# A change to a kernel

A Trainium2 kernel in raw Bass. Each change is traced through the code before it is run; then its result is given, and at the end why.

## The inputs

From the reference program:

~~~python
D_MODEL = 1024
BATCH = 1
SEQ = 512
DEPTH = 2
GRID_W = 64
CTX_LEN = 256
N_EVEN = (DEPTH + 1) // 2
N_ODD = DEPTH // 2
HEAD_DIM = 64
ATTN_HEADS = (D_MODEL // 2) // HEAD_DIM
ATTN_KV_HEADS = ATTN_HEADS // 4
ATTN_GROUP = ATTN_HEADS // ATTN_KV_HEADS
WINDOW = 128
ATTN_BLOCK = 128
ROPE_BASE = 10000.0
HGRN_EXPAND = 128
HGRN_WIDTH = D_MODEL // 2
HGRN_HEADS = HGRN_WIDTH // HGRN_EXPAND
HGRN_DK = HGRN_EXPAND
HGRN_DV = HGRN_EXPAND
CHUNK = 64
RET_HEADS = 4
RET_DK = D_MODEL // RET_HEADS
RET_DV = 2 * RET_DK
RET_BASE = 10000.0
FFN_HIDDEN = -(-8 * D_MODEL // (3 * 256)) * 256
A_Q = ATTN_HEADS * HEAD_DIM
A_KV = ATTN_KV_HEADS * HEAD_DIM
EVEN_PARTS = (('a_q', A_Q), ('a_k', A_KV), ('a_v', A_KV), ('b_q', HGRN_WIDTH), ('b_ff', HGRN_WIDTH),
              ('b_fb', HGRN_WIDTH), ('b_i', HGRN_WIDTH), ('b_g', HGRN_WIDTH))
EVEN_IN = A_Q + 2 * A_KV + 5 * HGRN_WIDTH
EVEN_OUT = A_Q + HGRN_HEADS * HGRN_DV
ODD_OUT = RET_HEADS * RET_DV
EPS = 1e-6
def setup_inputs(seed=0):
    out = dict(first_inputs(seed))
    for name, value in second_inputs(seed + 1).items():
        if name != "x":
            out[name + "_2"] = value
    return out
def setup_inputs(seed=0):
    import zlib
    import numpy as np
    out = dict(_drawn_inputs(seed))
    spreads = {}
    factors = {'norm_g': 3.002,
     'attn_qk_norm_g': 8.0,
     'attn_sink': 8.0,
     'hgrn_out_norm_g': 8.0,
     'hgrn_lb': 8.0,
     'conv_dw_b_2': 11.458,
     'conv_ln_b_2': 20.404,
     'diff_lambda_k2_2': 11.322,
     'post_mix_w_2': 4.056,
     'pre_mlp_w_2': 3.759,
     'post_mlp_w_2': 4.194,
     'conv_ln_w_2': 7.074,
     'diff_lambda_k1_2': 3.797,
     'diff_subln_w_2': 5.852,
     'delta_norm_w_2': 8.0}
    for name, (base, spread) in spreads.items():
        noise = np.random.default_rng([zlib.crc32(name.encode()), seed]).standard_normal(out[name].shape)
        drawn = base * np.exp(spread * noise) if base else spread * noise
        out[name] = jnp.asarray(drawn.astype(out[name].dtype))
    for name, factor in factors.items():
        out[name] = (out[name] * factor).astype(out[name].dtype)
    return out
~~~

## The kernel

This version passes the check below. Parts that the changes do not touch are left out, as marked.

~~~python
from contextlib import ExitStack
import math
import numpy as np
import concourse.bass as bass
from concourse import mybir
ALU = mybir.AluOpType
ACT = mybir.ActivationFunctionType
AXX = mybir.AxisListType.X
F32 = mybir.dt.float32
F32R = mybir.dt.float32r
F16, BF16 = mybir.dt.float16, mybir.dt.bfloat16
U32 = mybir.dt.uint32
P = 128
D = 1024
KD = D // P
CTX, SEQ = 256, 512
T = CTX + SEQ
# ... lines 18 to 22 left out
HD = 64
CH = 64
# ... lines 25 to 69 left out
DIFF_DIM, DIFF_STACK = 32, 96
SLOPES = [2.0 ** -2, 2.0 ** -4, 2.0 ** -6, 2.0 ** -8, 2.0 ** -1, 2.0 ** -3]
def constants():
# ... lines 73 to 90 left out
    same = p[:, None] // CH == p[None, :] // CH
# ... lines 92 to 96 left out
    for h in range(ODD_H):
        gf, gb = lg[h], lg[ODD_H - 1 - h]
        d = np.arange(7 * P)[None, :] - p[:, None] - 3 * P
        w = np.where(d >= 0, np.exp(gf * np.maximum(d, 0)), 0) + np.where(d <= 0, np.exp(gb * np.maximum(-d, 0)), 0)
        d = np.arange(5 * P)[None, :] - p[:, None] - P
        wc = np.exp(gf * (d + CTX)) + np.exp(gb * (SEQ - d))
        c[f"ret{h}"] = np.concatenate([w, wc], 1) * ODD_DK ** -0.5
    c["spread"] = (p[:, None] == 2 * (np.arange(6 * P)[None, :] // P) + np.arange(6 * P)[None, :] % P // HD) * 1.0
# ... lines 105 to 112 stand in the diff
        c[n] = np.asarray(c[n])
        at[n] = (off, c[n].shape[1])
        off += c[n].shape[1]
    table = np.concatenate([c[n].astype(np.int32).view(np.float32) if n.startswith("tri_") else
                            c[n].astype(np.float32) for n in names], 1)
# ... lines 118 to 120 left out
class Chain:
    def __init__(self, eng, sem):
        self.eng, self.sem, self.n = eng, sem, 0
    def __call__(self, ins):
        ins.then_inc(self.sem, 1)
        self.n += 1
        return self.n
    def wait(self, n=None):
# ... lines 129 to 137 left out
class Core:
# ... lines 139 to 141 left out
        def at_word(name, first, end, dtype=F32):
# ... lines 143 to 150 left out
        self.ps = nc.alloc_psum_tensor("banks", [P, 8, 512], F32)
# ... lines 152 to 154 left out
        self.at = at
        self.sets = [[nc.alloc_semaphore(f"stage{r}_{n}") for n in range(SET)] for r in range(3)]
        self.stages = 0
    def sb(self, first, width, rows=P):
# ... lines 159 to 171 left out
    def ident(self):
        return self.sb(IDENT0, P)
# ... lines 174 to 185 left out
        for _ in range(n):
# ... lines 187 to 199 left out
class Dense:
    def __init__(self, core, w, rhs, k_tiles, groups, col, segs, finish, split=False, widths=None):
        self.core, self.rhs, self.groups, self.col, self.segs, self.finish = core, rhs, groups, col, segs, finish
# ... lines 203 to 209 left out
        self.base, self.retired, self.started, self.third, self.packed = None, False, 0, False, False
        self.idle = self.begun = self.flip = self.shift = self.lead = 0
    def width(self, g):
        return self.widths.get(g, GW)
    def load(self, sp, i, u):
        core, C = self.core, len(self.chunks)
# ... lines 216 to 219 left out
        src = self.w[:, a:b, cols:cols + wd] if isinstance(cols, int) else self.w[:, a:b, bass.ds(cols, wd)]
        s = u % SLOTS
        sp.dma_start(core.slot(s)[:, 0:b - a, 0:wd], src).then_inc(core.ring_ready[s], 16)
# ... lines 223 to 250 left out
    def run(self, name, after=None, before=None, side=None):
        core, nc, C, B, G, K = self.core, self.core.nc, len(self.chunks), self.body, self.groups, self.K
# ... lines 253 to 266 left out
        if before is not None:
            before.take(sems[11:11 + early])
            finish.before = before
        if finish.SEMS:
            finish.take(sems[11 + early:11 + early + finish.SEMS])
        if side is not None:
            side.take(sems[11 + early + finish.SEMS:11 + early + finish.SEMS + beside], free=[even_free, odd_free])
# ... lines 274 to 281 left out
        lo, width = min(s[0] for s in self.segs), sum(s[1] for s in self.segs)
# ... lines 283 to 312 left out
        def splitter(eng, weights, tiles, halves_done, tiles_done, first, second, next_halves, extra=None):
# ... lines 314 to 370 left out
        with nc.Block() as block:
# ... lines 372 to 533 left out
            def _(act):
# ... lines 535 to 567 left out
                first, second = (before.scalar_first, before.scalar) if before is not None else (None, None)
# ... lines 569 to 571 left out
            def _(dve):
# ... lines 573 to 590 left out
                def next_halves(dve):
                    dve.wait_ge(next_high, 1)
                    ins = after.first_low(dve)
                    if lead:
                        ins.then_inc(next_low, 1)
                    for k in range(tiles_ahead):
                        dve.wait_ge(tile_high, k + 1)
                        ins = after.tile_low(dve, k)
# ... lines 599 to 603 left out
                first, second = (before.vector_first, before.vector) if before is not None else (None, None)
# ... lines 605 to 622 left out
class ResidualSum(Finish):
    SEMS = 2
    def __init__(self, core, nc, gate, segs, home):
# ... lines 626 to 633 left out
        def vector(dve, g, j, f, banks, free, gates):
            for n, (s, sw) in enumerate(segs):
                x = core.stream((g * 2 + f) * T + s, sw)
                ins = nc.vector.scalar_tensor_tensor(out=x, in0=banks[n], scalar=core.col(gate + (g * 2 + f) * 2 + n),
# ... lines 638 to 645 left out
    def take(self, sems):
        self.sq_done, self.added = sems
# ... lines 648 to 703 left out
class Swiglu(Finish):
    def __init__(self, core, nc, dst, segs):
        self.releases = (1, 0)
        def tile(g, j, f):
            return dst + ((g - j % 2) + f) * T
        def scalar(act, g, j, f, banks, half, free, done):
            for n, (lo, w) in enumerate(segs):
                ins = nc.scalar.activation(core.sb(tile(g, j, f) + lo, w), banks[n], ACT.Silu)
            ins.then_inc(free, 1)
        def vector(dve, g, j, f, banks, free, gates):
            dve.wait_ge(gates, g + f + 2)
            for n, (lo, w) in enumerate(segs):
                o = core.sb(tile(g, j, f) + lo, w)
                ins = nc.vector.tensor_tensor(o, o, banks[n], ALU.mult)
# ... lines 718 to 721 left out
def opening_stage(core, nc, a, x_in, ctx_in, home, following):
    at = lambda t, r, n, c0=0, cw=P: core.sb(T0 + t * P + c0, cw)[r:r + n]
# ... lines 724 to 755 left out
    with nc.Block() as block:
# ... lines 757 to 769 left out
        def _(pe):
# ... lines 771 to 778 left out
            def turn(g):
                pe.wait_ge(rows_copied, g + 1)
                if g >= 2:
                    pe.wait_ge(bias_added, g - 1)
                for q in range(4):
                    mm = nc.tensor.transpose(turned_bank(g)[:, 2 * q:2 * q + 2], row(g)[:, q * P:(q + 1) * P],
                                             core.sb(IDENT0, 2, 2))
                mm.then_inc(mods_turned, 1)
# ... lines 787 to 811 left out
        def _(dve):
# ... lines 813 to 829 left out
            for h in range(6):
                rows = slice((h % 2) * HD, (h % 2 + 1) * HD)
# ... lines 832 to 875 left out
class Modulation:
# ... lines 877 to 879 left out
        self.core, self.nc, self.mod_w, self.first, self.groups = core, nc, mod_w, first, groups
        self.slots, self.sums, self.halves_at = slots, sums, halves_at
        self.before, self.opens = None, False
    def take(self, sems, free):
        self.in0, self.in1, self.step, self.reduced = sems
        self.ready = [self.in0, self.in1]
# ... lines 886 to 896 left out
    def load(self, sp, at):
        S = len(self.slots)
# ... lines 899 to 907 left out
    def vector(self, dve, at):
        core, nc = self.core, self.nc
        for m in self.halves(at):
            q, h = divmod(m, 2)
            S = len(self.slots)
# ... lines 913 to 915 left out
            for k in range(4):
                for n in range(2):
                    c = core.col(COND0 + 2 * (4 * h + k) + n)
                    op = self.OPS * m + 2 * k + n
                    if h == 0 and k == 0:
                        ins = nc.vector.tensor_scalar(self.sum(q, n), self.slot(m)[:, k], c, None, ALU.mult)
                    else:
                        dve.wait_ge(self.step, op - 1)
                        ins = nc.vector.scalar_tensor_tensor(out=self.sum(q, n), in0=self.slot(m)[:, k], scalar=c,
# ... lines 925 to 931 left out
        nc, core = self.nc, self.core
# ... lines 933 to 953 left out
        core, nc = self.core, self.nc
# ... lines 955 to 966 left out
        self.core, self.nc, self.mod = core, nc, mod
        mod.opens = True
        self.tiles = [core.u(t) for t in range(self.N)]
        first, tail = U0 + 24 * T, U0 + 26 * T
# ... lines 971 to 980 left out
    def take(self, sems, free):
        self.mod.take(sems[:4], free)
        (self.squared, self.square_used, self.rooted, self.rstd_done, self.table_in, self.spread, self.copied, self.scaled,
         self.tables_in, self.swapped_even, self.swapped_odd, self.turned, self.roped, self.kdup_in, self.v_turned, self.mask_in,
         self.std_cleared) = sems[4:]
        self.swapped = [self.swapped_even, self.swapped_odd]
        self.free = free
# ... lines 988 to 990 left out
        core = self.core
# ... lines 992 to 1020 left out
        core, nc = self.core, self.nc
# ... lines 1022 to 1053 left out
        core, nc = self.core, self.nc
# ... lines 1055 to 1060 left out
        core, nc = self.core, self.nc
# ... lines 1062 to 1081 left out
        core, nc = self.core, self.nc
# ... lines 1083 to 1096 left out
        core, nc = self.core, self.nc
# ... lines 1098 to 1115 left out
        self.core, self.wide, self.quarters = core, wide, 6 if wide else 4
# ... lines 1117 to 1146 left out
    def __init__(self, core, nc, segs, gain, shift, scale, home, own=False):
        self.core, self.nc, self.segs, self.gain, self.shift, self.scale = core, nc, segs, gain, shift, scale
# ... lines 1149 to 1151 left out
    def take(self, sems):
        (self.squared, self.square_used, self.summed, self.std_done, self.rstd_done, self.spread, self.gains,
         self.scaled, self.high, self.shifted, self.low, self.pool_low, self.spare) = sems
# ... lines 1155 to 1176 left out
        nc, core = self.nc, self.core
# ... lines 1178 to 1200 left out
        core, nc = self.core, self.nc
# ... lines 1202 to 1215 left out
        core = self.core
# ... lines 1217 to 1223 left out
        core, nc = self.core, self.nc
# ... lines 1225 to 1248 left out
    def __init__(self, core, nc, gain, home, post=None):
        self.core, self.nc, self.gain, self.home, self.post = core, nc, gain, home, post
        self.kept = core.sb(Y0, SEQ)
        self.paired = post is not None
    def take(self, sems):
        (self.y_summed, self.y_std, self.y_rstd, self.y_spread, self.scaled, self.moved, self.pool_moved, self.high,
         self.low, self.squared, self.sq_used, self.summed, self.std_done, self.rstd_done, self.spread,
         self.spread_kept) = sems
# ... lines 1257 to 1298 left out
        core, nc = self.core, self.nc
# ... lines 1300 to 1319 left out
        core = self.core
# ... lines 1321 to 1337 left out
        core, nc = self.core, self.nc
# ... lines 1339 to 1368 left out
    (summed, std_done, rstd_done, spread, scaled, moved, turned, copied, stored) = core.sems(9)
# ... lines 1370 to 1415 left out
def group_norm(core, nc, name, groups, ones, count, segs, eps, then=None, scratch=T0):
# ... lines 1417 to 1421 left out
    first = [sum(len(x) for x in groups[:g]) for g in range(len(groups) + 1)]
# ... lines 1423 to 1485 left out
def head_norm(core, nc, name, items, pairs, count, segs, eps, then=None, scratch=T0):
# ... lines 1487 to 1491 left out
    rows = reach + R
# ... lines 1493 to 1590 left out
    pt = [core.sb(T0 + 2560 + b * 1280, 1280) for b in range(2)]
# ... lines 1592 to 1601 left out
    def blocks(s):
        return len(keys(steps[s][1])[0]) + 2
# ... lines 1604 to 1648 left out
            def turn(g):
                s, b, w = chunks[g]
                pe.wait_ge(normalised_even, s + 1)
                if b + w > blocks(s):
                    pe.wait_ge(normalised_odd, s + 1)
                if g >= 2:
                    pe.wait_ge(turned_copied, g - 1)
                if g - 2 in hosted:
                    pe.wait_ge(out_done, hosted[g - 2] + 1)
                for j in range(w):
                    mm = nc.tensor.transpose(core.ps[:, turn_bank(g), j * P:(j + 1) * P],
                                             pr[s % 2][:, (b + j) * P:(b + j + 1) * P], core.ident())
                mm.then_inc(turned, 1)
# ... lines 1662 to 1751 left out
def gla_stage(core, nc, name):
# ... lines 1753 to 1760 left out
    S = core.sb(o, NCH * P); o += NCH * P
# ... lines 1762 to 1770 left out
    R = len(runs)
# ... lines 1772 to 1780 left out
    with nc.Block() as block:
# ... lines 1782 to 1787 left out
        def _(act):
            def logs(h):
                pair = lambda ap: ap.rearrange("p (d t) -> p d t", t=T)
                src = core.sb(U0 + 10 * T, 8 * T).rearrange("p (d h t) -> p d h t", d=2, t=T)[:, :, h]
                first = (T0, U0 + 18 * T, U0 + 4 * T, U0 + 20 * T)[h]
# ... lines 1793 to 1861 left out
        def _(dve):
# ... lines 1863 to 1885 left out
            def mask_scores(r):
# ... lines 1887 to 1890 left out
                for e in range(2):
                    part = slice(e * CH, (e + 1) * CH)
                    mask = TRI[d][part, e * CH:(e + 1) * CH].bitcast(U32).rearrange("p (o t) -> p o t", o=1)
                    ins = nc.vector.copy_predicated(
# ... lines 1895 to 1897 left out
            def states(r):
# ... lines 1899 to 1903 left out
                for n in range(1, NCH):
                    c = order[n - 1]
                    if n == 1:
                        ins = nc.vector.tensor_copy(S[:, P:2 * P], added(c))
                    else:
                        dve.wait_ge(states_done, r * (NCH - 1) + n - 1)
                        ins = nc.vector.scalar_tensor_tensor(out=S[:, n * P:(n + 1) * P], in0=S[:, (n - 1) * P:n * P],
# ... lines 1911 to 1934 left out
        def _(pe):
# ... lines 1936 to 1948 left out
            def turn(r):
                pe.wait_ge(kd_done, r + 1)
                for t in range(6):
                    mm = nc.tensor.transpose(turned[:, t * P:(t + 1) * P], KDC[r % 2][:, t * P:(t + 1) * P], core.ident())
                mm.then_inc(kd_turned, 1)
            def add(h, c, e):
                rows = slice(e * CH, (e + 1) * CH)
# ... lines 1956 to 1966 left out
            for r, (h, d) in enumerate(runs):
# ... lines 1968 to 1981 left out
                for c in range(6):
                    cc = slice(c * P, (c + 1) * P)
# ... lines 1984 to 1997 left out
    both = [(0, CTX), (CTX, SEQ)]
# ... lines 1999 to 2002 left out
class OddHeads(Dense):
# ... lines 2004 to 2013 left out
        core, s = self.core, u % SLOTS
        cols = self.col(0, u)
        sp.dma_start(core.slot(s)[:, 0:KD, 0:GW], self.w[:, 0:KD, cols:cols + GW]).then_inc(core.ring_ready[s], 16)
    def run_heads(self, out0, following, before):
        core, nc, N = self.core, self.core.nc, self.UNITS
# ... lines 2019 to 2046 left out
        spare = lambda n: core.sb(X0 + 2 * n * T, 2 * T).rearrange("p (a t) -> p a t", t=T)[:, :, 0:CTX]
        two = lambda ap: ap.rearrange("p (a t) -> p a t", t=CTX)
# ... lines 2049 to 2051 left out
        with nc.Block() as block:
# ... lines 2053 to 2231 left out
            def _(dve):
# ... lines 2233 to 2257 left out
                def values(u, i):
                    for n in range(3):
                        dve.wait_ge(v_high, v_at(u) + n + 1)
                        nc.vector.tensor_tensor(tokens(VL, n, i), halved(u, n), tokens(VH, n, i).bitcast(F32),
                                                ALU.subtract).then_inc(v_low, 1)
                def weigh(h, j):
                    dve.wait_ge(scored, 6 * h + j + 1)
                    w0 = 3 * P - (j - 2) * P if j >= 2 else 7 * P + P - j * P
                    nc.vector.tensor_tensor(sq[j % 2], two(s_bank(j)), two(W[:, w0:w0 + SEQ]), ALU.mult).then_inc(weighted, 1)
                def weigh_low(h, j):
                    dve.wait_ge(score_high, 6 * h + j + 1)
                    nc.vector.tensor_tensor(two(st(j, 1)), sq[j % 2], two(st(j, 0)).bitcast(F32), ALU.subtract).then_inc(score_low, 1)
# ... lines 2270 to 2277 left out
                def normalize(h):
# ... lines 2279 to 2281 left out
                    for e in range(4):
                        nc.vector.tensor_tensor(two(out(h, e)), two(out(h, e)), std, ALU.mult).then_inc(normed, 1)
# ... lines 2284 to 2355 left out
class Convolutions:
# ... lines 2357 to 2364 left out
        self.core, self.nc, self.l, self.a, self.pl = core, nc, l, a, pl
# ... lines 2366 to 2378 left out
    def take(self, sems, free):
        (self.table_in, self.pads, self.gated, self.glu, self.deep_first, self.deep_tap, self.short_first, self.short_tap,
         self.silu_done, self.squared, self.square_used, self.rooted, self.inverted, self.spread, self.scaled,
         self.ln_summed, self.centred, self.ln_squared, self.normed, self.gate_pe, self.gate_dve, self.gate_act) = sems
        self.free = free
    def evacuated(self, eng, t):
        at = IN2_ORDER.index(t // 2)
# ... lines 2386 to 2402 left out
        core, nc, l = self.core, self.nc, self.l
# ... lines 2404 to 2412 left out
        if at in self.SHORT:
# ... lines 2414 to 2469 left out
    def gate_vector(self, dve, at):
        core, nc, pl = self.core, self.nc, self.pl
# ... lines 2472 to 2487 left out
        if at == 11:
# ... lines 2489 to 2494 left out
            nc.vector.tensor_tensor(pl.ekd, core.ps[:, 4, 48:96], pl.gsum, ALU.subtract).then_inc(self.gate_dve, 1)
# ... lines 2496 to 2499 left out
        core, nc, l = self.core, self.nc, self.l
# ... lines 2501 to 2514 left out
        if at in self.SHORT:
# ... lines 2516 to 2529 left out
        for _ in range(self.DEEP.get(at, 0)):
# ... lines 2531 to 2559 left out
        core, nc = self.core, self.nc
# ... lines 2561 to 2607 left out
class DeltaPlan:
    def __init__(self, core):
        o = S0
        def take(w):
            nonlocal o
            o += w
# ... lines 2614 to 2626 stand in the diff
            self.run[-1].update({n: [take(512) for _ in range(3)] for n in ("at", "qg")})
            self.run[-1].update({n: [take(256), take(256)] for n in ("rv", "kd")})
        self.at = [take(SEQ), take(SEQ)]
        self.dist, k_high = take(7 * P), take(SEQ)
        self.lamv, self.lamp = take(4 * 32), take(2 * 32)
# ... lines 2632 to 2636 left out
        self.both = [u2(core, 2), u2(core, 3)]
# ... lines 2638 to 2640 left out
def mixer_stage(core, nc, a, l, pl):
    LV, H, DD = 7, 6, DIFF_DIM
    lam0 = 0.8 - 0.6 * math.exp(-0.3 * l)
    (prep_in, row_read, diff_done, low_done, high_done, e_ready, qg_done, at_exp, e_exp, betas_in, e_scaled, at_masked,
     s_ready, at_done, ops_done, u_ready, level_masked, pt_done, pt_copied, xu_done, u_done, u_turned, x_done, seen, rv_done,
     vn_sum, vn_copied, ds_done, s_done, o_done, o_copied,
     lam_s, tokens_turned, v_copied, stack_even, stack_odd, pair_high, pair_low, scored, maxed, exped, inverted, rescaled,
     subtracted, turned, turned_copied, weighted, out_done, chain_s, loads_in, kv_copied) = core.sems(51)
# ... lines 2649 to 2660 stand in the diff
    score_bank = lambda m: core.ps[:, 5 + m, :]
# ... lines 2662 to 2682 stand in the diff
        return range(4) if d == 0 else range(3, -1, -1)
    steps = [(h, i) for h in range(6) for i in range(4)]
    N = len(steps)
    slots = LV * (H + 1)
# ... lines 2687 to 2695 left out
    with nc.Block() as block:
        @block.sync
        def _(sp):
            sp.dma_start(pl.pairs, core.const("pairs")).then_inc(loads_in, 16)
# ... lines 2700 to 2702 left out
            for h in range(H):
# ... lines 2704 to 2708 left out
                for m in range(2):
                    mp = (2 * h + m) % 4
                    for n, (high, low) in enumerate(parts):
                        for place, src in enumerate(((low, high, high), (high, low, high))[n]):
                            sp.dma_start(pl.stack[h % 2][m][n][place * DD:(place + 1) * DD].bitcast(F32),
                                         src[mp * DD:(mp + 1) * DD]).then_inc(stack_in[h % 2], 16)
        @block.tensor
        def _(pe):
            def prepare(h, step):
# ... lines 2718 to 2724 left out
                else:
                    pe.wait_ge(s_ready, h + 1)
                for c in range(4):
                    if step < 2:
                        g = cols(pl.gsum, h, step)[:, c:c + 1].broadcast_to([P, P])
                        mm = nc.tensor.transpose(prep_bank[:, cc(c)], g, core.ident())
                    else:
                        mm = nc.tensor.matmul(prep_bank[:, cc(c)], k[hh, cc(c)], (k if step == 2 else q)[hh, cc(c)],
# ... lines 2733 to 2764 stand in the diff
                k = u2(core, 16 + h // 2)
                pe.wait_ge(s_done, 6 * h + 2 * n)
                for d in range(2):
                    c = order(d)[n]
                    mm = nc.tensor.matmul(seen_bank(d), k[hh, cc(c)], pl.run[d]["s"][hh, (n - 1) * HD:n * HD],
                                          start=True, stop=True)
# ... lines 2771 to 2777 stand in the diff
                for d in range(2):
                    R, c = pl.run[d], order(d)[n]
                    mm = nc.tensor.matmul(vn_bank(d), u_of(h, d, c), R["rv"][h % 2][:, ch(c)], start=True, stop=True)
# ... lines 2781 to 2888 left out
            core.hold(7, 14)
            for h in range(H + 1):
# ... lines 2891 to 2901 stand in the diff
                        core.hold(1, 3)
                    if h < H and lv:
# ... lines 2904 to 2909 left out
        def _(act):
            def row_exp(h, d):
                act.wait_ge(prep_in, 4 * h + d + 1)
                nc.scalar.activation(pl.run[d]["qg"][h % 3][half(h)], prep_bank[half(h)], ACT.Exp).then_inc(row_read, 1)
# ... lines 2914 to 2917 left out
            def decay_exp(h):
                e = pl.run[0]["d"]
                act.wait_ge(e_ready, h + 1)
                nc.scalar.activation(e, e, ACT.Exp, scale=-1.0).then_inc(e_exp, 1)
            def prepare(h, step):
                if step < 2:
                    row_exp(h, step)
                if step == 1:
                    low_exp(h, 0)
# ... lines 2927 to 2938 stand in the diff
                nc.scalar.activation(u2(core, 19 + h // 2)[hh], out_bank[hh], ACT.Copy).then_inc(o_copied, 1)
            def copy_kv(b):
                act.wait_ge(tokens_turned, 3 + b + 1)
                nc.scalar.activation(kv_at(b), c4(kv_bank(b)), ACT.Copy).then_inc(kv_copied, 1)
# ... lines 2943 to 2955 left out
            def rescale(s):
                act.wait_ge(inverted, s + 1)
                second = pl.pr[s % 2][:, SEQ:]
                nc.scalar.activation(second, second, ACT.Copy, scale=sc(s, 7, 1)).then_inc(rescaled, 1)
            def copy(s, part):
# ... lines 2961 to 2963 left out
                nc.scalar.activation(pl.at[s % 2][:, two(part)], turn_bank, ACT.Copy).then_inc(turned_copied, 1)
            def out(s):
                h, i = steps[s]
                act.wait_ge(weighted, s + 1)
                nc.scalar.activation(u2(core, 4 + h // 2)[half(h), cc(i)], weigh_bank(half(h)), ACT.Copy).then_inc(out_done, 1)
# ... lines 2969 to 2974 left out
            copy_kv(2)
            low_exp(0, 0)
            low_exp(0, 1)
            copy_kv(3)
            copy_kv(4)
            copy_kv(5)
            act.wait_ge(lam_s, 1)
            nc.scalar.activation(core.sb(GX0 + 32, 2), core.sb(GX0 + 32, 2), ACT.Exp).then_inc(lam_s, 1)
            exps(0)
            for t in range(slots):
                h, lv = divmod(t, LV)
# ... lines 2986 to 2994 stand in the diff
                    copy(step_at(t, 3), 0)
                if step_at(t, 4) is not None:
# ... lines 2997 to 3008 left out
        def _(pool):
            def betas(h, d):
                if h:
                    pool.wait_ge(e_scaled, h)
                nc.gpsimd.tensor_tensor(c4(pl.bm[d]), mat(pl.cum[1 - d]), bc(cols(pl.beta, h, d), P),
                                        ALU.mult).then_inc(betas_in, 1)
            def betas_sum(h):
                pool.wait_ge(betas_in, 3 * h + 2)
                nc.gpsimd.tensor_tensor(pl.bm[0], pl.bm[0], pl.bm[1], ALU.add).then_inc(betas_in, 1)
            def scale_decay(h):
                e = pl.run[0]["d"]
                pool.wait_ge(betas_in, 3 * h + 3)
                pool.wait_ge(e_exp, h + 1)
                nc.gpsimd.tensor_tensor(e, e, pl.bm[0], ALU.mult).then_inc(e_scaled, 1)
            def mask_at(h, d):
                at = pl.run[d]["at"][h % 3]
                pool.wait_ge(at_exp, 2 * h + d + 1)
                nc.gpsimd.tensor_tensor(c4(at), c4(at), mat(pl.cum[d]), ALU.mult).then_inc(at_masked, 1)
            def operands(h, d):
                R = pl.run[d]
# ... lines 3029 to 3032 left out
                if h >= 2:
                    pool.wait_ge(o_done, h - 1)
# ... lines 3035 to 3050 stand in the diff
            betas_sum(0)
            scale_decay(0)
            pool.wait_ge(loads_in, 96)
            for lv in range(2):
# ... lines 3055 to 3066 stand in the diff
                        if lv == 1:
# ... lines 3068 to 3079 left out
        def _(dve):
            chain = Chain(dve, chain_s)
            def split(t):
                for n in range(2):
                    dve.wait_ge(pair_high, 2 * t + n + 1)
                    x = tiles_of(n, t)
                    nc.vector.scalar_tensor_tensor(out=x.bitcast(F32R), in0=x, scalar=(core.col(QSCALE0 + t), 1.0)[n],
                                                   in1=pl.high[n].bitcast(F32), op0=ALU.mult,
                                                   op1=ALU.subtract).then_inc(pair_low, 1)
# ... lines 3089 to 3116 left out
            def subtract(s):
# ... lines 3118 to 3122 left out
            def differences(h, d):
                dve.wait_ge(row_read, 2 * h + d + 1)
                nc.vector.tensor_tensor(c4(pl.run[d]["d"]), c4(prep_bank), bc(cols(pl.gsum, h, d), P),
                                        ALU.subtract).then_inc(diff_done, 1)
            def low(h, d):
                R = pl.run[d]
                dve.wait_ge(diff_done, 2 * h + d + 1)
                nc.vector.tensor_scalar(R["at"][h % 3], R["d"], 0.0, None, ALU.min).then_inc(low_done, 1)
# ... lines 3131 to 3141 left out
            def key_gram(h):
                dve.wait_ge(e_scaled, h + 1)
                dve.wait_ge(prep_in, 4 * h + 3)
                nc.vector.tensor_tensor(pl.s[h % 2], pl.run[0]["d"], prep_bank, ALU.mult).then_inc(s_ready, 1)
            def query_gram(h):
                dve.wait_ge(prep_in, 4 * h + 4)
                for d in range(2):
                    at = pl.run[d]["at"][h % 3]
# ... lines 3150 to 3162 stand in the diff
                    R, c = pl.run[d], order(d)[n]
                    rv = R["rv"][h % 2][:, ch(c)]
# ... lines 3165 to 3167 left out
            def values(h, n):
                dve.wait_ge(vn_sum, 4 * h + n + 1)
                for d in range(2):
                    nc.vector.tensor_copy(pl.run[d]["vn"][:, ch(n)], vn_bank(d)).then_inc(vn_copied, 1)
# ... lines 3172 to 3198 left out
            split(0)
            key_gram(0)
            update(0, 0)
            dve.wait_ge(loads_in, 96)
            lambdas()
            top(0)
            lambdas_difference()
            query_gram(0)
            for d in range(2):
                queries(0, d)
            for t in range(slots):
                h, lv = divmod(t, LV)
# ... lines 3211 to 3258 left out
    pl = DeltaPlan(core)
# ... lines 3260 to 3283 left out
    table, at = constants()
    core = Core(nc, table, at)
    ctx_seg, lat_seg = (0, CTX), (CTX, SEQ)
    both, lat = [lat_seg, ctx_seg], [lat_seg]
# ... lines 3288 to 3311 left out
    even_in.packed = True
# ... lines 3313 to 3330 left out
    before = PlainNorm(core, nc, PV0 + ROW_PREMIX, narrow)
    for l in range(2):
        before = second_layer(core, nc, a, l, lat, plain, into[l], into[1] if l == 0 else None, narrow, before, y)
# ... lines 3334 to 3355 left out
~~~

## The check

Each version is built for the chip and then run in the instruction-level simulator with its race detector on. The run must end, and the outputs must be finite and agree with the reference within bounds. A version can fail by a data race, a semaphore race, a deadlock, NaN or inf, wrong values, a read of memory that it has not written, or a refusal by the build. The simulator fills memory that was never written with NaN and refuses most reads of bytes that still belong to an earlier tile. The race detector takes semaphore waits and drains, with what follows from them, as order. Queue order serves between TensorE's matmuls and transposes, except in the row-tile case below; on another engine it does not order a compute instruction's write after an earlier compute instruction's read, whatever the distance. It also counts as data races, when nothing orders them, two engines on one PSUM bank and 32-partition quadrant, reads included; two matmuls from different row tiles of one tiling mode into one bank and quadrant; and two Pool instructions in which different Q7 cores both read or both write the same 16 partitions, the cores being counted from each operand's start partition. A wait on an engine's compute instruction covers its earlier compute instructions. Most reads of SBUF or PSUM bytes last written under another tensor's name are refused, padding included.

## Change 1, to the kernel above

~~~diff
--- before.py
+++ after.py
@@ -105,8 +105,8 @@
     c["dist"] = np.abs(p[:, None] - (np.arange(7 * P)[None, :] - 3 * P)) * 1.0
     c["cum_fw"] = (p[:, None] <= p[None, :]) * 1.0
     c["cum_bw"] = (p[:, None] >= p[None, :]) * 1.0
-    blocks = [p // (1 << lv) for lv in range(7)]
-    c["pairs"] = np.concatenate([b[:, None] // 2 * 2 + 1 - b[:, None] % 2 == b[None, :] for b in blocks], 1) * 1.0
+    blocks = [np.arange(HD) // (1 << lv) for lv in range(6)]
+    c["pairs"] = np.tile(np.concatenate([b[:, None] // 2 * 2 + 1 - b[:, None] % 2 == b[None, :] for b in blocks], 1) * 1.0, (2, 1))
     names = list(c)
     at, off = {}, 0
     for n in names:
@@ -2614,13 +2614,17 @@
             return core.sb(o - w, w)
         self.kt, self.vt = take(4 * DELTA_W), take(4 * DELTA_W)
         self.cum = [core.sb(X0 + 6 * T + d * P, P) for d in range(2)]
-        self.pairs = take(7 * P)
+        self.pairs, self.unit = take(6 * HD), take(HD)
         self.beta, self.g, self.gsum, self.eg, self.ekd = [core.sb(X0 + 7 * T + n * 48, 48) for n in range(5)]
         self.gl, self.nbge, self.sp, self.r = [core.sb(M0 + n * 48, 48) for n in range(4)]
         self.dtb, self.al = core.sb(A0, 12), core.sb(LBV0, 12)
-        self.u, self.s = [take(1024) for _ in range(3)], [take(512), take(512)]
-        self.level = [take(512) for _ in range(3)]
-        self.x, self.pt, self.bm = take(512), take(512), [take(512), take(512)]
+        self.u, self.s = [take(1024), take(1024)], [take(512), take(512)]
+        self.same, self.mixed, self.spare = [], [], take(256)
+        for _ in range(2):
+            self.same.append(take(256))
+            self.mixed.append(take(256))
+        self.level = [take(256) for _ in range(3)]
+        self.x, self.pt, self.bm = take(256), take(256), [take(512), take(512)]
         self.run = []
         for _ in range(2):
             self.run.append({n: take(w) for n, w in (("d", 512), ("vn", 256), ("s", 256))})
@@ -2649,12 +2653,13 @@
     stack_in = (stack_even, stack_odd)
     c4 = lambda ap: ap.rearrange("p (c n) -> p c n", c=4)
     bc = lambda ap, w: ap.rearrange("p (c o) -> p c o", o=1).broadcast_to([P, 4, w])
-    mat = lambda ap, n=4: ap.rearrange("p (o n) -> p o n", o=1).broadcast_to([P, n, ap.shape[1]])
+    mat = lambda ap, n=4: ap.rearrange("p (o n) -> p o n", o=1).broadcast_to([ap.shape[0], n, ap.shape[1]])
     cols = lambda t, h, d: t.rearrange("p (c n) -> p c n", n=12)[:, :, d * 6 + h]
     cc = lambda c: slice(c * P, (c + 1) * P)
     ch = lambda c: slice(c * HD, (c + 1) * HD)
     two = lambda e: slice(e * 2 * P, (e + 1) * 2 * P)
-    level_bank, x_bank, prep_bank, out_bank = (core.ps[:, b, :] for b in range(4))
+    prep_bank, out_bank = core.ps[:, 2, :], core.ps[:, 3, :]
+    pairs_bank, products_bank, x_bank = core.ps[:, 0, 0:256], core.ps[:, 0, 256:512], core.ps[:, 1, 0:256]
     seen_bank = lambda d: core.ps[:, 4, d * HD:(d + 1) * HD]
     vn_bank = lambda d: core.ps[:, 4, P + d * HD:P + (d + 1) * HD]
     ds_bank = lambda d, hh: core.ps[hh, 4, 2 * P + d * HD:2 * P + (d + 1) * HD]
@@ -2662,21 +2667,39 @@
     turn_bank = core.ps[:, 7, 0:2 * P]
     weigh_bank = lambda hh: core.ps[hh, 7, 2 * P:3 * P]
     level_of = lambda h, lv: h * LV + lv
-    turn_of = lambda h, lv, e: 2 * (h * (LV - 1) + lv - 1) + e
-    def blocks(h, lv):
-        ap, b = pl.u[h % 3], 1 << lv
-        return bass.AP(tensor=ap.tensor, offset=ap.offset + 512, ap=[ap.ap[0], [2 * b, 512 // (2 * b)], [b - 512, 2], [1, b]])
-    def chunk_blocks(h, lv, c):
-        ap, b = pl.u[h % 3], 1 << lv
-        return bass.AP(tensor=ap.tensor, offset=ap.offset + c * P + 512,
-                       ap=[ap.ap[0], [2 * b, P // (2 * b)], [b - 512, 2], [1, b]])
-    def kept_blocks(lv):
-        ap, b = x_bank, 1 << lv
-        return bass.AP(tensor=ap.tensor, offset=ap.offset, ap=[ap.ap[0], [2 * b, P // b], [2 * P + b, 2], [1, b]])
-    def packed(ap, lv):
-        return ap.rearrange("p (n e b) -> p n e b", e=2, b=1 << lv)
+    masked_of = lambda h, lv: h * (LV - 1) + lv
+    moved_at = lambda h, lv: h * (2 * LV - 1) + 2 * lv + 1
+    done_at = lambda h, lv: h * (2 * LV - 1) + min(2 * lv + 2, 2 * LV - 1)
+    turned_at = lambda h, lv: h * (2 * LV - 3) + 2 * lv - 1
+    saved_at = lambda h, lv: h * (2 * LV - 3) + 2 * lv
+    unit_at = lambda h: 2 * h + 1 if h else 2
+    full_at = lambda h: min(2 * h + 4, 2 * H + 1)
+    c64 = lambda ap: ap.rearrange("p (c n) -> p c n", n=HD)
+    def width(lv):
+        return 32 if lv in (2, 3, 4) else HD
+    def tile(ap, lv, c, e):
+        w = width(lv)
+        first = c * HD + e * w % HD
+        return ap[e * w:(e + 1) * w, first:first + w]
+    def unit(lv, e):
+        w = width(lv)
+        return core.ident()[e * w:(e + 1) * w, e * w:(e + 1) * w]
+    def mixed(h, lv):
+        return pl.mixed[h % 2] if lv in (0, 1, 3, 5) else pl.spare
+    def mixed_next(h, lv):
+        return mixed(h, lv + 1) if lv else mixed(h, 0)
+    def moved(ap, lv):
+        if lv == 5:
+            return c64(ap)[:, :, 32:64]
+        b = 1 << lv
+        return ap.rearrange("p (n r) -> p n r", r=4 * b)[:, :, b:3 * b]
+    def stayed(ap, lv):
+        if lv == 5:
+            return c64(ap)[:, :, 0:32]
+        b = 1 << lv
+        return bass.AP(tensor=ap.tensor, offset=ap.offset, ap=[ap.ap[0], [4 * b, 256 // (4 * b)], [3 * b, 2], [1, b]])
     def u_of(h, d, c):
-        return pl.u[h % 3][:, d * 512 + c * P:d * 512 + (c + 1) * P]
+        return pl.u[h % 2][:, d * 512 + c * P:d * 512 + (c + 1) * P]
     def half(h):
         return slice((h % 2) * HD, (h % 2 + 1) * HD)
     def order(d):
@@ -2733,32 +2756,43 @@
                                               start=True, stop=True)
                 mm.then_inc(prep_in, 1)
             def pairs(h, lv):
-                m = level_of(h, lv)
-                pe.wait_ge(level_masked, m + 1)
-                if m:
-                    pe.wait_ge(u_done, m)
+                if lv < LV - 1:
+                    pe.wait_ge(level_masked, masked_of(h, lv) + 1)
+                if lv == 0:
+                    pe.wait_ge(u_ready, unit_at(h))
+                if level_of(h, lv):
+                    pe.wait_ge(u_done, done_at(h, lv - 1) if lv else done_at(h - 1, LV - 1))
                 for c in range(4):
-                    o, s = level_bank[:, cc(c)], pl.level[m % 3][:, cc(c)]
-                    if lv:
-                        mm = nc.tensor.matmul(packed(o, lv), s, chunk_blocks(h, lv, c), start=True, stop=True)
-                    else:
-                        mm = nc.tensor.transpose(o, s, core.ident())
+                    for e in range(P // width(lv)):
+                        if lv < LV - 1:
+                            o, b = tile(pairs_bank, lv, c, e), tile(mixed(h, lv), lv, c, e)
+                            sib = tile(pl.level[masked_of(h, lv) % 3], lv, c, e)
+                        else:
+                            o, b = tile(pairs_bank, lv, c, 1 - e), tile((mixed(h, lv), pl.same[h % 2])[e], lv, c, e)
+                            sib = pl.s[h % 2][e * HD:(e + 1) * HD, c * P + (1 - e) * HD:c * P + (2 - e) * HD]
+                        mm = nc.tensor.matmul(o, sib, b, start=True, stop=True)
                 mm.then_inc(pt_done, 1)
-            def turn(h, lv, e):
-                pe.wait_ge(u_done, level_of(h, lv))
-                if turn_of(h, lv, e) == 0:
+            def turn(h, lv):
+                if lv < LV - 1:
+                    pe.wait_ge(u_done, moved_at(h, lv - 1))
+                else:
+                    pe.wait_ge(u_done, done_at(h, lv - 1))
+                if level_of(h, lv) == 1:
                     pe.wait_ge(kv_copied, 6)
-                if turn_of(h, lv, e):
-                    pe.wait_ge(x_done, turn_of(h, lv, e))
-                for d in range(2):
-                    for n in range(2):
-                        mm = nc.tensor.transpose(x_bank[:, cc(2 * d + n)], u_of(h, d, 2 * e + n), core.ident())
+                else:
+                    pe.wait_ge(x_done, turned_at(h, lv - 1) if lv > 1 else turned_at(h - 1, LV - 1))
+                for c in range(4):
+                    for e in range(P // width(lv)):
+                        src = mixed(h, lv) if lv == LV - 1 and e else pl.same[h % 2]
+                        mm = nc.tensor.matmul(tile(x_bank, lv, c, e), tile(src, lv, c, e), unit(lv, e), start=True, stop=True)
                 mm.then_inc(u_turned, 1)
             def products(h, lv):
-                pe.wait_ge(pt_copied, h * (LV - 1) + lv)
-                pe.wait_ge(x_done, turn_of(h, lv, 1) + 1)
+                pe.wait_ge(pt_copied, masked_of(h, lv))
+                pe.wait_ge(x_done, turned_at(h, lv))
                 for c in range(4):
-                    mm = nc.tensor.matmul(level_bank[:, cc(c)], pl.x[:, cc(c)], pl.pt[:, cc(c)], start=True, stop=True)
+                    for e in range(P // width(lv)):
+                        mm = nc.tensor.matmul(tile(products_bank, lv, c, e), tile(pl.x, lv, c, e), tile(pl.pt, lv, c, e),
+                                              start=True, stop=True)
                 mm.then_inc(xu_done, 1)
             def states_seen(h, n):
                 hh = half(h)
@@ -2771,7 +2805,8 @@
                 mm.then_inc(seen, 1)
             def values(h, n):
                 if n == 0:
-                    pe.wait_ge(u_done, level_of(h, LV - 1) + 1)
+                    pe.wait_ge(u_done, done_at(h, LV - 1))
+                    pe.wait_ge(u_ready, full_at(h))
                     pe.wait_ge(ops_done, 2 * h + 2)
                 else:
                     pe.wait_ge(rv_done, 6 * h + 2 * n)
@@ -2891,11 +2926,9 @@
                 for lv in range(LV):
                     t = level_of(h, lv)
                     if h < H and lv:
-                        turn(h, lv, 0)
+                        turn(h, lv)
                     if h < H and t:
                         pairs(h, lv)
-                    if h < H and lv:
-                        turn(h, lv, 1)
                     before(h, lv)
                     attend(t, 0)
                     if h == H:
@@ -2927,12 +2960,17 @@
                 if step == 2:
                     decay_exp(h)
                     low_exp(h, 1)
-            def kept(h, lv, e):
-                act.wait_ge(u_turned, turn_of(h, lv, e) + 1)
-                nc.scalar.activation(packed(pl.x[:, two(e)], lv), kept_blocks(lv), ACT.Copy).then_inc(x_done, 1)
+            def turned_copy(h, lv):
+                act.wait_ge(u_turned, masked_of(h, lv))
+                nc.scalar.activation(pl.x, x_bank, ACT.Copy).then_inc(x_done, 1)
             def pairs_copy(h, lv):
                 act.wait_ge(pt_done, level_of(h, lv) + 1)
-                nc.scalar.activation(pl.pt, level_bank, ACT.Copy).then_inc(pt_copied, 1)
+                nc.scalar.activation(pl.pt, pairs_bank, ACT.Copy).then_inc(pt_copied, 1)
+            def save(h, lv):
+                act.wait_ge(u_done, done_at(h, lv - 1))
+                if lv == 1 and h:
+                    act.wait_ge(u_ready, full_at(h - 1))
+                nc.scalar.activation(moved(mixed_next(h, lv), lv), moved(pl.same[h % 2], lv), ACT.Copy).then_inc(x_done, 1)
             def outputs(h):
                 hh = half(h)
                 act.wait_ge(o_done, h + 1)
@@ -2986,9 +3024,10 @@
                 if step_at(t, 4) is not None:
                     copy(step_at(t, 4), 1)
                 if h < H and lv:
-                    kept(h, lv, 0)
+                    turned_copy(h, lv)
                     pairs_copy(h, lv)
-                    kept(h, lv, 1)
+                    if lv < LV - 1:
+                        save(h, lv)
                 if step_at(t, 2) is not None:
                     rescale(step_at(t, 2))
                 if step_at(t, 3) is not None:
@@ -3035,16 +3074,35 @@
                 nc.gpsimd.tensor_tensor(c4(R["rv"][h % 2]), vt, bc(cols(pl.beta, h, d), HD), ALU.mult)
                 nc.gpsimd.tensor_tensor(c4(R["kd"][h % 2]), kt, bc(cols(pl.ekd, h, d), HD), ALU.mult).then_inc(ops_done, 1)
             def identity(h):
-                nc.gpsimd.tensor_copy(pl.u[h % 3].rearrange("p (c n) -> p c n", n=P),
-                                      mat(core.ident(), 8)).then_inc(u_ready, 1)
+                pool.wait_ge(u_ready, 1)
+                for ap in (pl.same[h % 2], pl.mixed[h % 2]):
+                    ins = nc.gpsimd.tensor_copy(c64(ap), mat(pl.unit))
+                ins.then_inc(u_ready, 1)
             def masked_level(h, lv):
-                m = level_of(h, lv)
+                m = masked_of(h, lv)
                 if lv == 0:
                     pool.wait_ge(s_ready, h + 1)
                 if m >= 3:
-                    pool.wait_ge(pt_done, m - 2)
-                nc.gpsimd.tensor_tensor(c4(pl.level[m % 3]), c4(pl.s[h % 2]), mat(pl.pairs[:, cc(lv)]),
-                                        ALU.mult).then_inc(level_masked, 1)
+                    before, at = divmod(m - 3, LV - 1)
+                    pool.wait_ge(pt_done, level_of(before, at) + 1)
+                for e in range(2):
+                    rows = slice(e * HD, (e + 1) * HD)
+                    ins = nc.gpsimd.tensor_tensor(c64(pl.level[m % 3][rows]), c4(pl.s[h % 2][rows])[:, :, ch(e)],
+                                                  mat(pl.pairs[rows, ch(lv)]), ALU.mult)
+                ins.then_inc(level_masked, 1)
+            def zeros():
+                for u in pl.u:
+                    nc.gpsimd.memset(c4(u[HD:P, 0:512])[:, :, 0:HD], 0.0)
+                    nc.gpsimd.memset(c4(u[0:HD, 512:1024])[:, :, HD:P], 0.0)
+            def full(h):
+                pool.wait_ge(u_done, done_at(h, LV - 2))
+                pool.wait_ge(x_done, saved_at(h, LV - 2))
+                for d, ap in enumerate((pl.same[h % 2], mixed(h, LV - 1))):
+                    for e in range(2):
+                        rows = slice(e * HD, (e + 1) * HD)
+                        ins = nc.gpsimd.tensor_copy(c4(pl.u[h % 2][rows, d * 512:(d + 1) * 512])[:, :, ch(e)], c64(ap[rows]))
+                ins.then_inc(u_ready, 1)
+            nc.gpsimd.tensor_tensor(pl.unit, core.ident()[:, 0:HD], core.ident()[:, HD:P], ALU.add).then_inc(u_ready, 1)
             identity(0)
             for d in range(2):
                 betas(0, d)
@@ -3055,12 +3113,15 @@
                 masked_level(0, lv)
             mask_at(0, 0)
             mask_at(0, 1)
+            zeros()
             for h in range(H):
                 for lv in range(LV):
-                    if lv + 2 < LV:
+                    if lv == LV - 1:
+                        full(h)
+                    if lv + 2 < LV - 1:
                         masked_level(h, lv + 2)
-                    elif h < H - 1:
-                        masked_level(h + 1, lv + 2 - LV)
+                    elif lv > 4 and h < H - 1:
+                        masked_level(h + 1, lv - 5)
                     if h < H - 1:
                         if lv == 0:
                             betas(h + 1, 0)
@@ -3150,13 +3211,24 @@
                     dve.wait_ge(at_masked, 2 * h + d + 1)
                     nc.vector.tensor_tensor(at, at, prep_bank, ALU.mult).then_inc(at_done, 1)
             def update(h, lv):
-                u = blocks(h, lv)
+                same, old, new = pl.same[h % 2], mixed(h, lv), mixed_next(h, lv) if lv < LV - 1 else None
                 if lv == 0:
-                    dve.wait_ge(u_ready, h + 1)
+                    dve.wait_ge(u_ready, unit_at(h))
                     dve.wait_ge(pt_done, level_of(h, lv) + 1)
                 else:
-                    dve.wait_ge(xu_done, h * (LV - 1) + lv)
-                nc.vector.tensor_tensor(u, u, packed(level_bank, lv), ALU.subtract).then_inc(u_done, 1)
+                    dve.wait_ge(xu_done, masked_of(h, lv))
+                if lv == LV - 1:
+                    for d in range(2):
+                        rows = slice(d * HD, (d + 1) * HD)
+                        ins = nc.vector.tensor_scalar(c4(pl.u[h % 2][rows, d * 512:(d + 1) * 512])[:, :, ch(1 - d)],
+                                                      c64(products_bank[rows]), -1.0, None, ALU.mult)
+                    ins.then_inc(u_done, 1)
+                    return
+                if lv:
+                    dve.wait_ge(x_done, saved_at(h, lv))
+                out = products_bank if lv else pairs_bank
+                nc.vector.tensor_tensor(moved(same, lv), moved(old, lv), moved(out, lv), ALU.subtract).then_inc(u_done, 1)
+                nc.vector.tensor_tensor(stayed(new, lv), stayed(old, lv), stayed(out, lv), ALU.subtract).then_inc(u_done, 1)
             def corrected(h, n):
                 dve.wait_ge(seen, 3 * h + n)
                 for d in range(2):
~~~

### Trace

1. Hunks in order.
- `constants`: `pairs` becomes [128, 6·64], two stacked copies of a 64-row mask.
- `DeltaPlan`: `pairs` 384 words, new `unit` 64, `u` two of 1024, new `spare`, `same`, `mixed`; `level`, `x`, `pt` 256 each.
- `mat` takes its partition count from `ap`; `pairs_bank` and `products_bank` are the two halves of PSUM bank 0, `x_bank` is bank 1, columns 0:256.
- New counters for `u_done`, `x_done`, `u_ready`, `level_masked`; helpers `width`, `tile`, `unit`, `mixed`, `moved`, `stayed`; `u` indexed `h % 2`.
- TensorE `pairs`, `turn`, `products` become tiled matmuls of 64 or 32 rows; `values` gains a `u_ready` wait; one `turn` per level.
- ScalarE `turned_copy`, `pairs_copy`, `save`.
- Pool `identity`, `masked_level`, `zeros`, `full`, the `pl.unit` sum, and the loop.
- VectorE `update`.

2. Space and operand legality. The old takes were 896 + 3072 + 1536 + 1024 = 6528 words; the new are 448 + 2048 + 1280 + 768 + 512 = 5056, so SBUF shrinks. In each matmul `lhsT` and `rhs` start on the same partition `e*w` (0, 32, 64 or 96), and the output is one slice of one bank. The Pool sum reads `ident` in SBUF only. `update` has one PSUM input per instruction. `stayed` keeps `ap.ap[0]` as its partition step and stays within 256 columns.

3. Counters. `u_done` gets 2 per level for lv 0..5 and 1 at lv 6, which is 13 = 2·LV−1 per head; `done_at(0,6)` = min(14,13) = 13, `done_at(5,6)` = 78. `x_done` gets `turned_copy` six times and `save` five times, 11 = 2·LV−3; `turned_at(0,1)` = 1, `saved_at(0,1)` = 2, `saved_at(0,5)` = 10, `turned_at(0,6)` = 11. `level_masked`: two before the loop, lv 0..3 give levels 2..5, lv 5 and 6 give the next head's 0 and 1, six per head, matching `masked_of`. `u_ready`: unit sum 1, `identity(0)` 2 = `unit_at(0)`. `unit_at(1)` = 3 and `full_at(0)` = 4 need `identity(1)` before `full(0)`; that call is in lines left out. `full_at(5)` = 13 = 1 + 6 + 6, the final total.

4. Row tiles within one level. The Trainium skill, "PSUM — Partial Sum Buffer", states that different row tiles may not access one bank at once without software synchronisation, and that two such writes of one tiling mode into one bank and quadrant raise a collision. For lv < 6 the row tile is `e` and the output partitions are `e*w:(e+1)*w`, so different row tiles land in different quadrants. `turn` and `products` at every level follow the same pattern, in banks 1 and 0. These pairs do not meet.

5. Does level 6 break that pattern? There `o = tile(pairs_bank, lv, c, 1 - e)` while `sib` and `b` sit on rows `e*64`. So row tile 0 writes bank 0, partitions 64:128, and row tile 64 writes bank 0, partitions 0:64, in the 64×64 mode. Its bank-0 neighbours on TensorE are `products(h,5)` before and `products(h,6)` after, both with `width` 64, where row tile 0 writes partitions 0:64 and row tile 64 writes 64:128. Same bank, same quadrants, same mode, opposite row tiles, so queue order does not serve.
Before: `pairs(0,6)` has `pe.wait_ge(u_done, done_at(0,5))` = 12; that increment comes from `update(0,5)`, which waited `xu_done` ≥ 5, the end of `products(0,5)`. Ordered.
After: `products(0,6)` has `pe.wait_ge(pt_copied, masked_of(0,6))` = 6; `pairs_copy(0,6)` waited `pt_done` ≥ 7, the last matmul of `pairs(0,6)`. Ordered.
Next head: `pairs(1,0)` waits `done_at(0,6)` = 13, which follows `xu_done` ≥ 6. Semaphore chains close all three.

6. Bank 0 between engines. `products(h,lv)` writes after `pairs_copy` read the bank (`pt_copied`). `update` reads after `xu_done`. `pairs(h,lv)` writes after both subtractions of the level before (`done_at`). At lv 0 VectorE reads `pairs_bank` after `pt_done`, and no `pairs_copy` runs. In bank 1, `turn(0,2)` waits `turned_at(0,1)` = 1 and `turn(1,1)` waits `turned_at(0,6)` = 11, each the previous ScalarE read.

7. Narrow levels and whole-buffer copies. At lv 2..4 a tile covers rows `e*32` and columns `c*64 + (e*32 % 64)`, half of each bank region, yet `pl.x`, `pl.pt` and `update` read all 256 columns. The other half was written at lv 0 or 1 with width 64, so it is written memory holding stale values. Those land in the off-diagonal 32-blocks of `same` and `mixed`.

8. Does the stale part reach lv 5? `moved(.., 5)` is columns 32:64. New `same`[32:64] = `old` − product with `old = pl.mixed`; new `spare`[32:64] = `same`[32:64] by `save`; `spare`[0:32] = `old` − product. At lv 5 the 64-wide `turn` reads all of `pl.same`, and `pairs` reads all of `pl.mixed`. `update(h,2)` writes `moved(same, 2)` on all partitions from `products_bank`, whose off-diagonal blocks still hold the lv 1 products. Those products come from factors with 2-blocks and a sibling mask of 4-blocks, so off the 32-block diagonal they are zero. Levels 2..4 never overwrite them, so zeros are subtracted from zeros. `spare` is first filled by `save(0,1)` and `stayed` of `update(0,1)`, which together cover all columns. The suspicion closes on arithmetic.

9. SBUF order around `same` and `mixed`. `update(h,lv)` overwrites `moved(same)` after `saved_at` and after `xu_done`, which covers `turn`. `save(0,2)` writes `pl.mixed` after `done_at(0,1)` = 4; its TensorE reader `pairs(0,1)` is covered by the earlier `pt_done` wait. At lv 0 the first subtraction reads `moved(old)` and the second writes `stayed`, disjoint columns. `save(1,1)` writes `spare` after `full_at(0)`, the Pool read; VectorE follows through `saved_at(1,1)`. `save(0,2)` reads `same` and `update(0,1)` read `pl.mixed`, both behind `done_at`.

10. Pool neighbours. `identity` reads `pl.unit` after `u_ready` ≥ 1. In `masked_level` and `full`, every operand of one instruction starts at `e*64`. Counted from the start partition, rows 64:128 of `pl.s` fall to cores 0–3, whereas a full-height Pool access gives them to cores 4–7. Is any buffer touched both ways by Pool? `identity(h)` writes `same` full-height and `full` reads halves, ordered through `u_done`; two `identity` writes use the same cores. `full(0)` reads rows 64:128 of `same[0]`, then `identity(2)` writes them full-height; its own wait is only `u_ready` >= 1, and its place is in lines left out. `zeros` and `full` write disjoint blocks of `u` on shared partitions with equal starts.

11. `full(2)` rewrites `pl.u[0]`, read by `values(0, n)`. TensorE runs head 0's values during head 1, ahead of `products(2,5)`, and `done_at(2,5)` = 38 follows `xu_done`, which covers earlier matmuls. The ring of two holds on that chain.

12. Weighing. Counters agree, spaces shrink, and every printed cross-engine access has a wait. The riskiest new access is the crossed row tile in `pairs(h,6)`, closed by `pe.wait_ge(u_done, ...)` and `pe.wait_ge(pt_copied, masked_of(h, lv))`. The open point is `identity(h+2)` after `full(h)`, a possible race resting on unprinted lines. The forecast is a pass.

Verdict before the run: it passes the check (chance of passing: 57 in 100).

### Result

The version failed with a data race.

~~~text
RaceCondition: Serialization hazard (Pool instruction with Q7 core 0 reading SBUF partitions 64-79 then Pool instruction with Q7 core 4 reading SBUF partitions 64-79): the earlier instruction is Pool instruction #76 and engine Pool is only synchronized with Pool instructions through #72 when the current instruction issues; two Q7 cores both reading, or both writing, the same 16 SBUF partitions at the same time can corrupt data and hang the Pool engine (seen on trn2 hardware). Make the Pool engine wait for the earlier instruction's completion before it issues the current one.
Earlier instruction:
I-21763 :  PL TensorTensor out=[dt.float32@work_50_set+1580992:[[24576, 64], [1, 256]]] in=[dt.float32@work_50_set+1578496:[[24576, 64], [128, 4], [1, 64]], dt.float32@work_50_set+1576000:[[24576, 64], [0, 4], [1, 64]]] op=AluOpType.mult  update:S[stage1_16]++1
Current instruction:
I-21765 :  PL TensorTensor wait:S[stage1_7]>=1 out=[dt.float32@work_50_set+11200:[[24576, 128], [1, 512]]] in=[dt.float32@work_50_set+11200:[[24576, 128], [1, 512]], dt.float32@stream_49_set+4608:[[6144, 128], [0, 4], [1, 128]]] op=AluOpType.mult  update:S[stage1_11]++1
~~~

## Trying a fix

The message pairs I-21763, the `e` = 1 multiply of `masked_level(0, 1)` that increments `level_masked`, with I-21765, `mask_at(0, 0)`, whose printed wait is `at_exp` >= 1. Cores count from the operand's start: from partition 64, core 0 reads 64-79; in the full-height multiply core 4 does. Pool is synchronized only through #72, not #76. Step 10 looked for a shared buffer, but shared partitions suffice. The `rows` loop of `masked_level` set this off; `full` and the first memset of `zeros` also start at 64. A repair can put waits where the start changes, some beside left-out calls, or leave no Pool operand starting at 64. The latter covers all neighbours. `identity(h + 2)` also has no wait of its own for the reads of `full(h)`.

~~~diff
--- before.py
+++ after.py
@@ -2758,5 +2758,5 @@
             def pairs(h, lv):
                 if lv < LV - 1:
-                    pe.wait_ge(level_masked, masked_of(h, lv) + 1)
+                    pe.wait_ge(level_masked, 2 * masked_of(h, lv) + 2)
                 if lv == 0:
                     pe.wait_ge(u_ready, unit_at(h))
@@ -3075,5 +3075,7 @@
                 nc.gpsimd.tensor_tensor(c4(R["kd"][h % 2]), kt, bc(cols(pl.ekd, h, d), HD), ALU.mult).then_inc(ops_done, 1)
             def identity(h):
-                pool.wait_ge(u_ready, 1)
+                pool.wait_ge(u_ready, full_at(h - 2) if h >= 2 else 1)
+                if h >= 2:
+                    pool.wait_ge(u_done, done_at(h - 2, LV - 1))
                 for ap in (pl.same[h % 2], pl.mixed[h % 2]):
                     ins = nc.gpsimd.tensor_copy(c64(ap), mat(pl.unit))
@@ -3086,12 +3088,13 @@
                     before, at = divmod(m - 3, LV - 1)
                     pool.wait_ge(pt_done, level_of(before, at) + 1)
-                for e in range(2):
-                    rows = slice(e * HD, (e + 1) * HD)
-                    ins = nc.gpsimd.tensor_tensor(c64(pl.level[m % 3][rows]), c4(pl.s[h % 2][rows])[:, :, ch(e)],
-                                                  mat(pl.pairs[rows, ch(lv)]), ALU.mult)
-                ins.then_inc(level_masked, 1)
+                for e in (1, 0):
+                    rows = slice(0, (e + 1) * HD)
+                    if e == 0:
+                        pool.wait_ge(level_masked, 2 * m + 1)
+                    nc.gpsimd.tensor_tensor(c64(pl.level[m % 3][rows]), c4(pl.s[h % 2][rows])[:, :, ch(e)],
+                                            mat(pl.pairs[rows, ch(lv)]), ALU.mult).then_inc(level_masked, 1)
             def zeros():
                 for u in pl.u:
-                    nc.gpsimd.memset(c4(u[HD:P, 0:512])[:, :, 0:HD], 0.0)
+                    nc.gpsimd.memset(c4(u[:, 0:512])[:, :, 0:HD], 0.0)
                     nc.gpsimd.memset(c4(u[0:HD, 512:1024])[:, :, HD:P], 0.0)
             def full(h):
@@ -3099,7 +3102,6 @@
                 pool.wait_ge(x_done, saved_at(h, LV - 2))
                 for d, ap in enumerate((pl.same[h % 2], mixed(h, LV - 1))):
-                    for e in range(2):
-                        rows = slice(e * HD, (e + 1) * HD)
-                        ins = nc.gpsimd.tensor_copy(c4(pl.u[h % 2][rows, d * 512:(d + 1) * 512])[:, :, ch(e)], c64(ap[rows]))
+                    rows = slice(0, HD)
+                    ins = nc.gpsimd.tensor_copy(c4(pl.u[h % 2][rows, d * 512:(d + 1) * 512])[:, :, ch(0)], c64(ap[rows]))
                 ins.then_inc(u_ready, 1)
             nc.gpsimd.tensor_tensor(pl.unit, core.ident()[:, 0:HD], core.ident()[:, HD:P], ALU.add).then_inc(u_ready, 1)
@@ -3219,4 +3221,7 @@
                     dve.wait_ge(xu_done, masked_of(h, lv))
                 if lv == LV - 1:
+                    for d, ap in enumerate((same, old)):
+                        rows = slice(HD, P)
+                        nc.vector.tensor_copy(c4(pl.u[h % 2][rows, d * 512:(d + 1) * 512])[:, :, ch(1)], c64(ap[rows]))
                     for d in range(2):
                         rows = slice(d * HD, (d + 1) * HD)
~~~

Each printed Pool operand now starts at partition 0, so shared partitions keep their cores. `masked_level` writes full height, waits, then rewrites rows 0:64; `level_masked` counts two per level and TensorE waits accordingly. VectorE copies the lower halves before its last `u_done`, after `xu_done` has covered level 5; `values` already waits for both engines. Space and other counts are unchanged. The risks are the new `identity` waits meeting a left-out order in a deadlock, and a second hidden race. Chance of passing: 73 in 100.

The patched version passed the check.

The run confirms that no race, deadlock or wrong value remains in the simulator; the patched version was not run on a chip. The patch cures the fault: shared partitions keep their cores. In exchange, `masked_level` writes full height, waits for itself and rewrites rows 0:64, and VectorE takes the lower copies of `full`. The `identity` waits were never tested alone, and the place of the later `identity` calls is in lines left out, so their need is unproven.

## Why change 1 failed

The check's rule decides: two unordered Pool instructions race when different Q7 cores both read, or both write, the same 16 partitions, with cores counted from each operand's start. The test is shared partitions, whatever the buffer. The passing kernel had the same neighbours, but `masked_level` was full height there, so the cores matched. The message reports that the overlap can corrupt data and hang the Pool engine, seen on trn2.

The trace in hindsight. Step 10 came close. It noted that "rows 64:128 of `pl.s` fall to cores 0–3, whereas a full-height Pool access gives them to cores 4–7". It then asked "Is any buffer touched both ways by Pool?", which assumes that the hazard needs a shared buffer.

What the same step says of `zeros` and `full` is true, but it compares `zeros` with no other Pool instruction. The memset starting at 64 follows `mask_at(0, 1)`, a full-height write, with no wait between them in the printed lines. That is likely a second instance, which no run reported; the patched version makes this memset full height.

Step 12's forecast of a pass was wrong: it weighed waits between engines, but of the pairs within Pool only `identity(h+2)` after `full(h)`, which is not the reported pair. In the patched version Pool's `full` keeps rows 0:64 only, where the cores match, and `identity` has explicit waits. The counts in steps 2 and 3 recount correctly: 6528 and 5056 words, 13 and 11 per head. The patched version raises `level_masked` from six per head to twelve.

To carry over. When a change alters the start partition of an operand of a Pool compute instruction, compare it with the Pool instructions that no wait orders against it, reads with reads and writes with writes, by partition and Q7 core, regardless of buffer. Where different cores meet on the same 16 partitions, make Pool wait for the earlier instruction's completion, choose starts that give those partitions to the same cores, or move one of the two to another engine.
